# A change to a kernel

A Trainium2 kernel in raw Bass. Each change is traced through the code before it is run; then its result is given, and at the end why.

## The inputs

From the reference program:

~~~python
D_MODEL = 2048
BATCH = 1
SEQ = 512
DEPTH = 1
DEC_BATCH = 8
DEC_SEQ = 1
PAST_LEN = 4096
PAGE_SIZE = 128
GLA_HEADS = 4
GLA_KEY_W = D_MODEL // 2
GLA_VAL_W = D_MODEL
GLA_DK = GLA_KEY_W // GLA_HEADS
GLA_DV = GLA_VAL_W // GLA_HEADS
GLA_RANK = 16
GLA_GATE_NORM = 16.0
GLA_CHUNK = 64
GMLP_W = D_MODEL // 2
GMLP_GROUPS = 4
GMLP_DG = GMLP_W // GMLP_GROUPS
GMLP_CHUNK = 128
N_MEM = 256
XA_HEADS = 4
XA_W = D_MODEL // 2
XA_DH = XA_W // XA_HEADS
N_BRANCH = 3
PEER_HEADS = 8
PEER_KEY_DIM = 256
PEER_HALF = PEER_KEY_DIM // 2
N_KEYS = 128
N_EXPERTS = N_KEYS * N_KEYS
PEER_TOPK = 16
PEER_BLOCK = 128
EPS = 1e-6
IN_SIZES = (GLA_KEY_W, GLA_KEY_W, GLA_VAL_W, GLA_VAL_W, GLA_RANK, GMLP_W, GMLP_W, XA_W, N_BRANCH * D_MODEL)
IN_COLS = GLA_KEY_W * 2 + GLA_VAL_W * 2 + GLA_RANK + GMLP_W * 2 + XA_W + N_BRANCH * D_MODEL
kernel_name = "hybrid_gla_gmlp_peer_decode_step"
~~~

The reference program's inputs, by name, type and shape:

~~~text
x_prompt: float32 [1, 512, 2048]
x_sample: float32 [8, 1, 2048]
mem_prompt: float32 [1, 256, 2048]
state_gla: float32 [1, 8, 4, 256, 512]
cache_mem_k: float32 [1, 8, 256, 4, 256]
cache_mem_v: float32 [1, 8, 256, 4, 256]
norm_mix_g: float32 [1, 2048]
w_in: float32 [1, 2048, 15376]
b_gate: float32 [1, 6144]
w_alpha_up: float32 [1, 16, 1024]
b_alpha: float32 [1, 1024]
gla_norm_g: float32 [1, 2048]
gmlp_ln_g: float32 [1, 1024]
gmlp_ln_b: float32 [1, 1024]
gmlp_w_s: float32 [1, 4, 128, 128]
gmlp_b_s: float32 [1, 4, 128]
mem_norm_g: float32 [1, 2048]
w_mem_kv: float32 [1, 2048, 2048]
w_br_gla: float32 [1, 2048, 2048]
w_br_gmlp: float32 [1, 1024, 2048]
w_br_xattn: float32 [1, 1024, 2048]
w_out: float32 [1, 2048, 2048]
norm_ffn_g: float32 [1, 2048]
peer_w_q: float32 [1, 2048, 2048]
peer_sub_k1: float32 [1, 8, 128, 128]
peer_sub_k2: float32 [1, 8, 128, 128]
peer_u: float32 [1, 16384, 2048]
peer_v: float32 [1, 16384, 2048]
norm_final_g: float32 [2048]
~~~

## The kernel

This version passes the check below. Parts that the changes do not touch are left out, as marked.

~~~python
from contextlib import ExitStack
from dataclasses import dataclass
import numpy as np
import concourse.bass as bass
from concourse import mybir
from concourse.alu_op_type import AluOpType as ALU
ACT = mybir.ActivationFunctionType
AX = mybir.AxisListType
F32 = mybir.dt.float32
F32R = mybir.dt.float32r
U32 = mybir.dt.uint32
P = 128
D = 2048
KT = D // P
TP = 512
TS = 8
TN = TP + TS
MEM = 256
EPS = 1e-6
HEADS = 4
DK = 256
DV = 512
RANK = 16
CH = 128
NCH = TP // CH
SUB = 32
GATE_NORM = 16.0
CLAMP = float(np.exp(40.0))
# ... lines 29 to 41 left out
GP = 2 * CH
WA = GP + TS
WB = GP
HALF = WA // 2
WZ = WA + WB
N_MEM0 = 0
N_XQ = 16
N_Q = N_XQ + 8
N_K = N_Q + 8
N_V = N_K + 8
N_LOW = N_V + 16
N_GU = N_LOW + 1
N_GV = N_GU + 8
N_R = N_GV + 8
N_G = N_R + 16
N_BA = N_G + 48
N_BC = N_BA + 16
N_BB = N_BC + 8
N_OUT = N_BB + 8
N_WQ = N_OUT + 16
N_END = N_WQ + 16
N_U0 = N_R + 12
N_UNITS = N_U0 + 4 * TS
N_UEND = N_END + NU
C_MIX, C_FFN, C_MEM, C_BG, C_BA, C_GLA = 0, 16, 32, 48, 96, 104
NCOLS = 120
SBUF0 = 16512
# ... lines 69 to 77 stand in the diff
    b: int
    w: int
    units: int
# ... lines 81 to 85 left out
    def samples(self):
        return self.b == 0
GA = Group(0, WA, 3, 0, 0, 0, 0)
GB = Group(1, WB, 2, 3, 2, HEADS, WA)
def unit(u):
    return (CH, slice(u * CH, (u + 1) * CH)) if u < 2 else (TS, slice(GP, WA))
def mixer_kernel(nc, ins, outs):
    ctx = ExitStack()
    with ctx:
        def sb(name, shape, dt, at):
            return nc.alloc_sbuf_tensor_at("sb_" + name, shape, dt, offset=SBUF0 + at)
        def sem(name):
            return ctx.enter_context(nc.semaphore(name))
        def dram(name, shape):
            return nc.dram_tensor("dram_" + name, shape, F32).ap()
        ident = sb("ident", [P, P], F32, 0)
        ones = sb("ones", [P, P], F32, 512)
        tri = sb("tri", [P, P], F32, 1024)
        pcols = sb("pcols", [P, NCOLS], F32, 1536)
# ... lines 105 to 114 left out
        R_RAW = 9344
        raw = sb("raw", [P, 3, D], F32, R_RAW)
        R_M = R_RAW + 3 * 8192
        R_SM = R_M + 97792
        R_P = R_SM + 3808
# ... lines 120 to 131 left out
        bra = sb("bra", [P, KT, WA], F32, R_M)
        state = sb("state", [P, 8, DV], F32, R_M + 16896)
        bcum = sb("bcum", [P, 8, GP], F32, R_M + 33280)
        gx = bcum
        gy = sb("gy", [P, 8, GP], F32, R_M + 41472)
        qe = sb("qe", [P, 8, CH], F32, R_M + 41472)
        kd = sb("kd", [P, 8, CH], F32, R_M + 45568)
        eb = sb("eb", [P, 8, CH], F32, R_M + 49664)
        ki = sb("ki", [P, 2, 8, CH], F32, R_M + 53760)
        kdtok = sb("kdtok", [P, 1024], F32, R_M + 61952)
        w_up = sb("w_up", [RANK, 1024], F32, R_M + 61952)
        scores_t = sb("scores_t", [P, HEADS, CH], F32, R_M + 66048)
# ... lines 144 to 147 left out
        vtok = sb("vtok", [P, D], F32, R_M + 86528)
        norm_a = sb("norm_a", [P, HEADS, CH], F32, R_M + 94720)
        low = sb("low", [RANK, GP], F32, R_M + 94720)
        keep = sb("keep", [P, GP], F32, R_M + 96768)
# ... lines 152 to 161 left out
        os_ = sb("os_", [P, KT, TS], F32, R_SM + 1280)
        sqs = sb("sqs", [P, KT, TS], F32, R_SM + 1792)
        norm_s = sb("norm_s", [P, HEADS, TS], F32, R_SM + 2304)
# ... lines 165 to 169 left out
        qk = sb("qk", [P, HEADS, TS], F32, R_P + 67072)
# ... lines 171 to 175 left out
        rs = bra[:, :, GP:WA]
# ... lines 177 to 201 left out
        x1 = sb("x1", [P, KT, WA], F32, R_M)
        h2 = sb("h2", [P, KT, WA], F32, R_M + 16896)
        stage = [sb("stage0", [P, D], F32, R_M + 33792), sb("stage1", [P, D], F32, R_M + 41984)]
# ... lines 205 to 211 stand in the diff
        sc = [sb("sc0", [P, PH, 2, NK], F32, R_P + 57344), sb("sc1", [P, PH, 2, NK], F32, R_P + 49152),
              sb("sc_s", [P, PH, 2, NK], F32, R_P + 49152),
              sb("sc2", [P, PH, 2, NK], F32, R_M + 75264), sb("sc3", [P, PH, 2, NK], F32, R_RAW + 16384)]
        R_S = R_P + 65536
# ... lines 216 to 225 left out
        sums = sb("sums", [P, 16], F32, R_S + 4928)
# ... lines 227 to 254 left out
        squares = sb("squares", [P, D], F32, R_RAW + 8192)
        htok2 = sb("htok2", [TS, D], F32, R_RAW)
        psum = ctx.enter_context(nc.psum_tensor("psum", [P, 8, 512], F32))
# ... lines 258 to 261 left out
        state_dram = dram("state", [P, 8, DV])
# ... lines 263 to 276 left out
        out_ready = sem("out_ready")
        evac_done = sem("evac_done")
        z_stored = [sem(f"z_stored{i}") for i in range(4)]
        squares_ready = sem("squares_ready")
        SQUARES_GLA, SQUARES_Y = 6, 11
        sums_ready = sem("sums_ready")
        spread_ready = sem("spread_ready")
        root_in = sem("root_in")
        root_out = sem("root_out")
        ROOTS_GLA, ROOTS_SP, ROOTS_X1, ROOTS_Y = (3, 7), (6, 12), (9, 14), 15
        normed = sem("normed")
# ... lines 288 to 317 left out
        low_loaded = sem("low_loaded")
        up_ready = sem("up_ready")
        up_read = sem("up_read")
        gx_ready = sem("gx_ready")
        gy_ready = sem("gy_ready")
        bcum_ready = sem("bcum_ready")
        chunk_loaded = sem("chunk_loaded")
        eb_ready = sem("eb_ready")
        qe_ready = sem("qe_ready")
        kd_in = sem("kd_in")
        kd_exp = sem("kd_exp")
        kd_ready = sem("kd_ready")
        sub_in = sem("sub_in")
        sub_exp = sem("sub_exp")
        sub_ready = sem("sub_ready")
        sub_scored = sem("sub_scored")
        sc_ready = sem("sc_ready")
        rows_turned = sem("rows_turned")
        rows_tok = sem("rows_tok")
        kd_turned = sem("kd_turned")
        kd_tok = sem("kd_tok")
        o_ready = sem("o_ready")
        o_summed = sem("o_summed")
        o_normed = sem("o_normed")
        o_read = sem("o_read")
        kv_ready = sem("kv_ready")
        kv_read = sem("kv_read")
        state_done = sem("state_done")
        state_stored = sem("state_stored")
        vc_loaded = sem("vc_loaded")
        rc_loaded = sem("rc_loaded")
        st_in = [sem(f"st_in{i}") for i in range(2)]
        st_out = [sem(f"st_out{i}") for i in range(2)]
# ... lines 351 to 356 left out
        os_ready = sem("os_ready")
# ... lines 358 to 363 left out
        stage_stored = [sem("stage_stored0"), sem("stage_stored1")]
# ... lines 365 to 423 left out
        def products(pe, slot, acts, kts, w0, bank, ntok, ready=None):
# ... lines 425 to 443 left out
        def place_b(n):
            return BLOCKS_B.index(n)
        def raw_use_b(k):
            return RAW_A[k % 3] + k // 3 + 1
        def load_b(sp, k):
            if k >= len(BLOCKS_B):
                return
            if k < 3:
# ... lines 452 to 465 stand in the diff
            last.then_inc(out_ready, 1)
        PLAIN = [(N_MEM0, N_XQ, ACT.Copy, MEM), (N_XQ, N_LOW, ACT.Copy, WA), (N_LOW, N_GU, ACT.Copy, WA),
                 (N_GU, N_GV, ACT.Gelu, WA), (N_GV, N_R, ACT.Gelu, WA), (N_R, N_R + 4, ACT.Silu, WZ), (N_R + 4, N_R + 8, ACT.Silu, WZ), (N_R + 8, N_U0, ACT.Silu, WZ),
                 (N_U0, N_G, ACT.Silu, WZ),
# ... lines 470 to 511 left out
        def row_of(rows, s, half=0):
# ... lines 513 to 908 left out
        def pe_project(pe):
            for n0, n1, func, ntok in PLAIN:
# ... lines 911 to 946 left out
                    seg_loop(pe, n0 + ATT_MAX, n1, body)
                    continue
# ... lines 949 to 977 stand in the diff
            return range(g.c0, g.c0 + 2)
# ... lines 979 to 991 stand in the diff
            for c in chunks(g)[:-1]:
                sp.wait_ge(kd_ready, c + 1)
                sp.wait_ge(sub_ready, 4 * c + 4)
                sp.wait_ge(qe_ready, c + 2)
                load_chunk(sp, c + 1, ((qc, N_Q, 8), (kc, N_K, 8)), chunk_loaded)
# ... lines 997 to 1004 stand in the diff
                sp.dma_start(dst[:], z[n:n + k, :, t0:t0 + CH].rearrange("n p t -> p n t")).then_inc(loaded, 16)
        def rc_of(c):
            return bra[:, :, cols(c)]
        def pool_gla(pool):
            for k in range(2):
                pool.wait_ge(st_out[k], 16 * TS * HEADS // 2)
            pool.wait_ge(st_read, TS * HEADS)
            pool.wait_ge(evac_done, N_BA)
# ... lines 1013 to 1015 left out
            nc.gpsimd.memset(keep[:].rearrange("p (c t) -> p c t", t=CH)[:, :, 0:1], 0.0).then_inc(pool_made, 1)
            pool.wait_ge(bcum_ready, 1)
            for c in chunks(GA):
                b = bcum[:, :, cols(c)]
                if c > 0:
                    pool.wait_ge(kd_turned, c)
# ... lines 1022 to 1042 stand in the diff
                    pe.wait_ge(sub_ready, 4 * c + i + 1)
                    if i == 0 and c > 0:
                        pe.wait_ge(sc_ready, c)
# ... lines 1046 to 1066 left out
                for h in range(HEADS):
                    for j in range(4):
                        at = psum[:, h, j * P:(j + 1) * P]
# ... lines 1070 to 1076 left out
                for f in range(8):
                    if f >= 2:
                        pe.wait_ge(kv_read, 8 * c + f - 1)
                    nc.tensor.matmul(psum[:, 5 + f % 2, :], kdtok[:, f * P:(f + 1) * P],
                                     vtok[:, (f // 2) * DV:(f // 2 + 1) * DV], start=True, stop=True).then_inc(kv_ready, 1)
                pe.wait_ge(squares_ready, SQUARES_GLA + c + 2)
                pe.wait_ge(root_in, ROOTS_GLA[g.b] + c + 1)
                for h in range(HEADS):
                    for j in range(4):
                        last = nc.tensor.matmul(psum[:, 7, h * CH:(h + 1) * CH], ones[:], vc[:, 4 * h + j, :],
# ... lines 1087 to 1097 stand in the diff
                nc.scalar.activation(gy[:, 4 * k:4 * k + 4], gy[:, 4 * k:4 * k + 4], ACT.Exp, scale=-1.0)
# ... lines 1099 to 1108 stand in the diff
                nc.scalar.activation(ki[:, i % 2, :, 0:rows_of(i)], ki[:, i % 2, :, 0:rows_of(i)], ACT.Exp,
                                     scale=1.0 / GATE_NORM).then_inc(sub_exp, 1)
            def exps_ahead(c):
                sub_exps(c, 0)
                sub_exps(c, 1)
                act.wait_ge(kd_in, c + 1)
                nc.scalar.activation(kd[:], kd[:], ACT.Exp, scale=1.0 / GATE_NORM).then_inc(kd_exp, 1)
            exps_ahead(g.c0)
            for c in chunks(g):
# ... lines 1118 to 1125 left out
                act.wait_ge(rows_turned, c + 5)
                if c > 0:
                    act.wait_ge(kv_ready, 8 * c)
                nc.scalar.activation(vtok[:].rearrange("p (b f) -> p b f", b=4), psum[:, 0:4, :], ACT.Copy).then_inc(rows_tok, 1)
                if c + 1 < g.c0 + 2:
                    exps_ahead(c + 1)
                act.wait_ge(o_ready, c + 1)
                nc.scalar.activation(vc[:].rearrange("p (h j) t -> p h (j t)", h=4), psum[:, 0:4, :],
# ... lines 1134 to 1158 stand in the diff
                dve.drain()
# ... lines 1160 to 1187 stand in the diff
                if 4 * c + i >= 2:
                    dve.wait_ge(sub_scored, 4 * c + i - 1)
                nc.vector.tensor_tensor(qi[:, i % 2], bcum[:, :, t0 + i * SUB:t0 + (i + 1) * SUB],
                                        mid.to_broadcast([P, 8, SUB]), ALU.subtract)
                nc.vector.tensor_tensor(ki[:, i % 2, :, 0:rows], mid.to_broadcast([P, 8, rows]),
                                        bcum[:, :, t0:t0 + rows], ALU.subtract)
                dve.drain().then_inc(sub_in, 1)
            def sub_products(c, i):
                rows = rows_of(i)
                dve.wait_ge(sub_exp, 4 * c + i + 1)
                nc.vector.scalar_tensor_tensor(out=qi[:, i % 2], in0=qi[:, i % 2], scalar=CLAMP,
                                               in1=qc[:, :, i * SUB:(i + 1) * SUB], op0=ALU.min, op1=ALU.mult)
                nc.vector.scalar_tensor_tensor(out=ki[:, i % 2, :, 0:rows], in0=ki[:, i % 2, :, 0:rows], scalar=CLAMP,
                                               in1=kc[:, :, 0:rows], op0=ALU.min, op1=ALU.mult)
                dve.drain().then_inc(sub_ready, 1)
            def products_ahead(c):
                dve.wait_ge(chunk_loaded, 32 * (c + 1))
                sub_products(c, 0)
                sub_products(c, 1)
                dve.wait_ge(kd_exp, c + 1)
# ... lines 1208 to 1216 stand in the diff
                if c > 0:
                    dve.wait_ge(o_ready, c)
                nc.vector.scalar_tensor_tensor(out=qe[:], in0=qc[:], scalar=DK ** -0.5, in1=eb[:], op0=ALU.mult,
# ... lines 1220 to 1229 stand in the diff
                    sl = slice(i * SUB, (i + 1) * SUB)
                    nc.vector.tensor_tensor(scores_t[0:rows, :, sl],
                                            psum[0:rows, 4, :].rearrange("p (h t) -> p h t", h=HEADS)[:, :, sl],
                                            tri[0:rows, sl].unsqueeze(1).to_broadcast([rows, HEADS, SUB]), ALU.mult)
                dve.drain().then_inc(sc_ready, 1)
# ... lines 1235 to 1243 stand in the diff
                    nc.vector.scalar_tensor_tensor(out=state[:, f, :], in0=state[:, f, :], scalar=eb[:, f, CH - 1:CH],
                                                   in1=psum[:, 5 + f % 2, :], op0=ALU.mult, op1=ALU.add).then_inc(kv_read, 1)
# ... lines 1246 to 1256 stand in the diff
                v4 = vc[:].rearrange("p (h j) t -> p h j t", h=HEADS)
                nc.vector.tensor_tensor(v4, psum[:, 0:4, :].rearrange("p h (j t) -> p h j t", j=4),
# ... lines 1259 to 1264 stand in the diff
            if g.samples:
                sp.dma_start(kvt[:], z[0:16, :, 0:MEM].rearrange("n p t -> p n t")).then_inc(kvt_loaded, 16)
            else:
                sp.dma_start(kvt[:, 0:8, :], z[0:8, :, 0:MEM].rearrange("n p t -> p n t")).then_inc(kvt_loaded, 16)
                sp.dma_start(vmem[:], outs["mem_v"].rearrange("(m p) f -> p m f", p=P)).then_inc(kvt_loaded, 16)
# ... lines 1270 to 1277 left out
        def pe_attention(pe, g):
            h0 = g.h0
            def scores(h):
                if h >= 2:
                    pe.wait_ge(att_exp, h0 + h)
                for tt in range(2):
                    for dt in range(2):
                        last = nc.tensor.matmul(psum[:, 2 * (h % 2), tt * MEM:(tt + 1) * MEM],
                                                xq[:, 2 * h + dt, tt * P:(tt + 1) * P], kvt[:, 2 * h + dt, :],
                                                start=(dt == 0), stop=(dt == 1))
                last.then_inc(att_scores, 1)
# ... lines 1289 to 1360 left out
        def dve_attention(dve, g, beside=lambda k: None):
# ... lines 1362 to 1414 left out
        def sp_merge(sp, n0, n1, gates=(True, True)):
# ... lines 1416 to 1548 left out
        def dve_spatial(dve, g, beside=lambda k: None):
# ... lines 1550 to 1852 left out
        N_ROWS = V_S + TS + 1
# ... lines 1854 to 2410 left out
        def _(sp):
# ... lines 2412 to 2421 left out
            sp_merge(sp, N_BB, N_OUT - 2)
            sp_merge(sp, N_OUT - 2, N_OUT, gates=(False, True))
# ... lines 2424 to 2430 stand in the diff
            sp_merge_b(sp, N_BA, N_BC)
            sp_spatial(sp, GB)
# ... lines 2433 to 2436 left out
            sp.wait_ge(state_stored, 32)
# ... lines 2438 to 2442 left out
        def _(act):
# ... lines 2444 to 2446 left out
            act.wait_ge(o_normed, 3)
# ... lines 2448 to 2450 left out
            act_merge(act, N_BC, N_BB)
            act_spatial(act, GA)
# ... lines 2453 to 2459 stand in the diff
            act_attention(act, GB)
            act_spatial(act, GB)
# ... lines 2462 to 2465 left out
        def _(dve):
# ... lines 2467 to 2478 left out
            gone = [0]
            def beside(k, limit=N_ROWS):
# ... lines 2481 to 2488 stand in the diff
            dve_spatial(dve, GB, beside)
            dve_merge_b(dve, N_BB, N_OUT, beside, (2, 1))
# ... lines 2491 to 2497 left out
        def _(pe):
# ... lines 2499 to 2501 left out
            pe_merge(pe, N_BA, N_BC, of_a, range(KT), ready=lambda kt: wait_piece(pe, kt, 9))
# ... lines 2503 to 2507 left out
            pe.wait_ge(br_hi, BR_A)
            pe.wait_ge(br_lo, BR_A)
# ... lines 2510 to 2516 stand in the diff
            pe.wait_ge(br_hi, BR_A + HEADS)
            pe_merge_b(pe, N_BC, N_BB, brb)
            pe_spatial(pe, GB)
# ... lines 2520 to 2530 left out
def lay_out(inputs):
# ... lines 2532 to 2543 left out
    q, k, v, r, low, gu, gv, xq, g = [w[:, cuts[i]:cuts[i + 1]] for i in range(9)]
    low = np.concatenate([low, np.zeros((D, P - RANK), w.dtype)], 1)
# ... lines 2546 to 2551 left out
    cols = np.concatenate([a("norm_mix_g")[0], a("norm_ffn_g")[0], a("mem_norm_g")[0],
# ... lines 2553 to 2574 left out
_OUTS = [("y_prompt", (TP, D)), ("y_sample", (TS, D)), ("gla_p", (HEADS, DK, DV)), ("gla_s", (TS, HEADS, DK, DV)),
# ... lines 2576 to 2581 left out
    ins = {k[3:]: nc.dram_tensor(k, v.shape, mybir.dt.from_np(v.dtype), kind="ExternalInput").ap() for k, v in arrays.items()}
    outs = {k: nc.dram_tensor(f"out_{k}", shape, F32, kind="ExternalOutput").ap() for k, shape in _OUTS}
# ... lines 2584 to 2590 left out
~~~

## The check

Each version is built for the chip and then run in the instruction-level simulator with its race detector on. The run must end, and the outputs must be finite and agree with the reference within bounds. A version can fail by a data race, a semaphore race, a deadlock, NaN or inf, wrong values, a read of memory that it has not written, or a refusal by the build. The simulator fills memory that was never written with NaN and refuses most reads of bytes that still belong to an earlier tile.

## Change 1, to the kernel above

~~~diff
--- before.py
+++ after.py
@@ -69,9 +69,12 @@
 def outputs_before(n):
     return n + max(0, min(n, N_OUT) - N_BC)
 OUTS_A = outputs_before(N_END)
-BLOCKS_B = tuple(range(N_XQ, N_R)) + tuple(range(N_BA, N_END))
+PROJECTIONS_B = (N_LOW,) + tuple(range(N_Q, N_LOW)) + tuple(range(N_GU, N_R)) + tuple(range(N_XQ, N_Q))
+BLOCKS_B = PROJECTIONS_B + tuple(range(N_BA, N_END))
 def out_b(n):
-    return OUTS_A + (n - N_XQ if n <= N_R else N_R - N_XQ + outputs_before(n) - N_BA)
+    return OUTS_A + (PROJECTIONS_B.index(n) if n < N_R else N_R - N_XQ + outputs_before(n) - N_BA)
+def done_b(n):
+    return out_b(n) + 1 if n < N_R else out_b(n + 1)
 OUTS_U = out_b(N_END)
 @dataclass(frozen=True)
 class Group:
@@ -205,7 +208,18 @@
         pq = sb("pq", [P, KT, WA], F32, R_M + 50176)
         keys = sb("keys", [P, PH, 2, NK], F32, R_M + 67072)
         sq2 = sb("sq2", [P, WA], F32, R_SM)
-        hxb2 = sb("hxb2", [P, KT, WB], F32, R_M + 75264)
+        hxb2 = sb("hxb2", [P, KT, WB], F32, R_M + 80384)
+        ki_b = sb("ki_b", [P, 8, CH], F32, R_M + 53760)
+        w_up_b = sb("w_up_b", [RANK, 1024], F32, R_M + 57856)
+        kc_b = sb("kc_b", [P, 8, CH], F32, R_M + 57856)
+        kdtok_b = sb("kdtok_b", [P, 1024], F32, R_M + 57856)
+        scores_b = sb("scores_b", [P, HEADS, CH], F32, R_M + 61952)
+        qi_b = sb("qi_b", [P, 2, 8, SUB], F32, R_M + 64000)
+        qc_b = sb("qc_b", [P, 8, CH], F32, R_M + 66048)
+        vc_b = sb("vc_b", [P, KT, CH], F32, R_M + 70144)
+        vtok_b = sb("vtok_b", [P, D], F32, R_M + 70144)
+        norm_b = sb("norm_b", [P, HEADS, CH], F32, R_M + 78336)
+        low_b = sb("low_b", [RANK, GP], F32, R_M + 78336)
         ring = [sb(f"ring{i}", [P, D], F32, R_P + 8192 * i) for i in range(RING)]
         htok = sb("htok", [P, D], F32, R_P + 49152)
         acc = sb("acc", [P, D], F32, R_P + 57344)
@@ -452,14 +466,14 @@
                 sp.wait_ge(hi_ready, N_END)
                 sp.wait_ge(lo_ready, N_END)
             else:
-                sp.wait_ge(out_ready, out_b(BLOCKS_B[k - 3] + 1))
+                sp.wait_ge(out_ready, done_b(BLOCKS_B[k - 3]))
             sp.dma_start(raw[:, k % 3, :], ins["wstream"][BLOCKS_B[k]]).then_inc(raw_landed[k % 3], 16)
         def bank_b(q):
-            return psum[:, q % 4, 0:WB]
+            return psum[:, 6 + q % 2 if q < out_b(N_BA) else q % 4, 0:WB]
         def products_b(pe, n, q, acts, kts, w0):
             k = place_b(n)
             pe.wait_ge(raw_landed[k % 3], 16 * raw_use_b(k))
-            pe.wait_ge(evac_done, q - 3)
+            pe.wait_ge(evac_done, q - (1 if q < out_b(N_BA) else 3))
             for i, kt in enumerate(kts):
                 last = nc.tensor.matmul(bank_b(q), raw[:, k % 3, w0 + i * P:w0 + (i + 1) * P], acts[:, kt, 0:WB],
                                         start=(i == 0), stop=(i == len(kts) - 1))
@@ -949,29 +963,14 @@
                 seg_loop(pe, n0, n1, body)
         Z_A = ((N_BA + 1) // 2, N_BA // 2, 0, 0)
         def z_slot(n):
-            return (n - N_XQ) % 4
+            return place_b(n) % 4
         Z_B = tuple(Z_A[k] + len(range(k, N_R - N_XQ, 4)) for k in range(4))
         def z_buffer(n):
             return (zst, gt)[z_slot(n) // 2][:, z_slot(n) % 2, 0:WB]
         def z_use_b(n):
-            return Z_A[z_slot(n)] + (n - N_XQ) // 4 + 1
+            return Z_A[z_slot(n)] + place_b(n) // 4 + 1
         def func_of(n):
             return [func for n0, n1, func, _ in PLAIN if n0 <= n < n1][0]
-        def sp_project_b(sp):
-            for n in range(N_XQ, N_R):
-                load_b(sp, place_b(n) + 3)
-                sp.wait_ge(evac_done, out_b(n + 1))
-                sp.dma_start(z[n, :, WA:WZ], z_buffer(n)).then_inc(z_stored[z_slot(n)], 16)
-        def act_project_b(act):
-            for n in range(N_XQ, N_R):
-                act.wait_ge(out_ready, out_b(n + 1))
-                if z_use_b(n) > 1:
-                    act.wait_ge(z_stored[z_slot(n)], 16 * (z_use_b(n) - 1))
-                nc.scalar.activation(z_buffer(n), bank_b(out_b(n)), func_of(n)).then_inc(evac_done, 1)
-        def pe_project_b(pe):
-            pe.wait_ge(normed, 14)
-            for n in range(N_XQ, N_R):
-                products_b(pe, n, out_b(n), hxb2, range(KT), 0)
         def rows_of(i):
             return (32, 64, 128, 128)[i]
         def chunks(g):
@@ -979,13 +978,10 @@
         def cols(c):
             return slice(c % 2 * CH, (c % 2 + 1) * CH)
         def sp_gla(sp, g):
-            for k in range(4 if g.b else 2):
-                sp.wait_ge(z_stored[k], 16 * (Z_B if g.b else Z_A)[k])
+            for k in range(2):
+                sp.wait_ge(z_stored[k], 16 * Z_A[k])
             sp.wait_ge(cache_used, 2 * TS)
             sp.dma_start(low[:], z[N_LOW, 0:RANK, g.z0:g.z0 + GP]).then_inc(low_loaded, 16)
-            if g.b:
-                sp.dma_start(w_up[:], ins["w_up"]).then_inc(low_loaded, 16)
-                sp.dma_start(state[:], state_dram[:]).then_inc(rc_loaded, 16)
             load_chunk(sp, g.c0, ((qc, N_Q, 8), (kc, N_K, 8)), chunk_loaded)
             sp.dma_start(bra[:, :, 0:g.w], z[N_R:N_G, :, g.z0:g.z0 + g.w].rearrange("n p t -> p n t")).then_inc(rc_loaded, 16)
             load_chunk(sp, g.c0, ((vc, N_V, 16),), vc_loaded)
@@ -997,8 +993,7 @@
                 sp.wait_ge(o_normed, c + 2)
                 load_chunk(sp, c + 1, ((vc, N_V, 16),), vc_loaded)
             sp.wait_ge(state_done, g.c0 + 2)
-            dst = outs["gla_p"].rearrange("h (k p) v -> p (h k) v", p=P) if g.b else state_dram[:]
-            sp.dma_start(dst, state[:]).then_inc(state_stored, 16)
+            sp.dma_start(state_dram[:], state[:]).then_inc(state_stored, 16)
         def load_chunk(sp, c, what, loaded):
             t0 = c // 2 * WA + cols(c).start
             for dst, n, k in what:
@@ -1022,21 +1017,18 @@
                 nc.gpsimd.tensor_tensor(kd[:], b[:, :, CH - 1:CH].to_broadcast([P, 8, CH]), b,
                                         ALU.subtract).then_inc(kd_in, 1)
         def pe_gla(pe, g):
-            pe.wait_ge(evac_done, out_b(N_BA) if g.b else N_BA)
-            pe.wait_ge(low_loaded, 80 if g.b else 48)
+            pe.wait_ge(evac_done, N_BA)
+            pe.wait_ge(low_loaded, 48)
             for f in range(8):
                 nc.tensor.matmul(psum[:, f, 0:GP], w_up[:, f * P:(f + 1) * P], low[:], start=True,
                                  stop=True).then_inc(up_ready, 1)
-            pe.wait_ge(up_read, 8 * g.b + 8)
-            if g.samples:
-                pe.wait_ge(squares_ready, SQUARES_GLA + 1)
-                for h in range(HEADS):
-                    for j in range(4):
-                        last = nc.tensor.matmul(psum[:, 7, h * TS:(h + 1) * TS], ones[:], sqs[:, 4 * h + j, :],
-                                                start=(j == 0), stop=(j == 3))
-                last.then_inc(o_summed, 1)
-            else:
-                pe.wait_ge(rc_loaded, 48)
+            pe.wait_ge(up_read, 8)
+            pe.wait_ge(squares_ready, SQUARES_GLA + 1)
+            for h in range(HEADS):
+                for j in range(4):
+                    last = nc.tensor.matmul(psum[:, 7, h * TS:(h + 1) * TS], ones[:], sqs[:, 4 * h + j, :],
+                                            start=(j == 0), stop=(j == 3))
+            last.then_inc(o_summed, 1)
             for c in chunks(g):
                 for i in range(4):
                     rows = rows_of(i)
@@ -1087,11 +1079,10 @@
                                                 start=(j == 0), stop=(j == 3))
                 last.then_inc(o_summed, 1)
         def act_gla(act, g):
-            if g.samples:
-                act.wait_ge(os_ready, 1)
-                nc.scalar.activation(sqs[:], os_[:], ACT.Square).then_inc(squares_ready, 1)
+            act.wait_ge(os_ready, 1)
+            nc.scalar.activation(sqs[:], os_[:], ACT.Square).then_inc(squares_ready, 1)
             for k in range(2):
-                act.wait_ge(gx_ready, 2 * g.b + 3 + k)
+                act.wait_ge(gx_ready, 3 + k)
                 nc.scalar.activation(gy[:, 4 * k:4 * k + 4], gx[:, 4 * k:4 * k + 4], ACT.Abs)
             act.drain()
             for k in range(2):
@@ -1099,10 +1090,9 @@
             act.drain()
             for k in range(2):
                 nc.scalar.activation(gy[:, 4 * k:4 * k + 4], gy[:, 4 * k:4 * k + 4], ACT.Ln, bias=1.0).then_inc(gy_ready, 1)
-            if g.samples:
-                act.wait_ge(root_in, ROOTS_GLA[0] + 1)
-                nc.scalar.activation(norm_s[:], norm_s[:], ACT.Sqrt).then_inc(root_out, 1)
-            act.wait_ge(bcum_ready, g.b + 1)
+            act.wait_ge(root_in, ROOTS_GLA[0] + 1)
+            nc.scalar.activation(norm_s[:], norm_s[:], ACT.Sqrt).then_inc(root_out, 1)
+            act.wait_ge(bcum_ready, 1)
             def sub_exps(c, i):
                 act.wait_ge(sub_in, 4 * c + i + 1)
                 nc.scalar.activation(qi[:, i % 2], qi[:, i % 2], ACT.Exp, scale=1.0 / GATE_NORM)
@@ -1134,25 +1124,23 @@
                                      ACT.Square).then_inc(squares_ready, 1)
                 act.wait_ge(root_in, ROOTS_GLA[g.b] + c + 2)
                 nc.scalar.activation(norm_a[:], norm_a[:], ACT.Sqrt).then_inc(root_out, 1)
-        def dve_gla(dve, g, beside=lambda k: None):
-            if g.samples:
-                for k in range(2):
-                    dve.wait_ge(st_out[k], 16 * TS * HEADS // 2)
+        def dve_gla(dve, g):
+            for k in range(2):
+                dve.wait_ge(st_out[k], 16 * TS * HEADS // 2)
             for f in range(8):
-                dve.wait_ge(up_ready, 8 * g.b + f + 2)
+                dve.wait_ge(up_ready, f + 2)
                 nc.vector.tensor_scalar(gx[:, f, :], psum[:, f, 0:GP], pcols[:, C_BA + f:C_BA + f + 1], None,
                                         ALU.add).then_inc(up_read, 1)
                 if f % 4 == 3:
                     dve.drain().then_inc(gx_ready, 1)
-            beside(3)
-            dve.wait_ge(rc_loaded, 48 if g.b else 16)
+            dve.wait_ge(rc_loaded, 16)
             for kt in range(KT):
                 last = nc.vector.tensor_scalar(bra[:, kt, 0:g.w], bra[:, kt, 0:g.w], pcols[:, C_GLA + kt:C_GLA + kt + 1], None,
                                                ALU.mult)
             dve.drain()
             dve.wait_ge(pool_made, 2)
             for k in range(2):
-                dve.wait_ge(gy_ready, 2 * g.b + 2 + k)
+                dve.wait_ge(gy_ready, 2 + k)
                 q = slice(4 * k, 4 * k + 4)
                 nc.vector.scalar_tensor_tensor(out=gx[:, q], in0=gx[:, q], scalar=0.0, in1=gy[:, q], op0=ALU.min,
                                                op1=ALU.subtract)
@@ -1160,28 +1148,19 @@
                 for f in range(4 * k, 4 * k + 4):
                     nc.vector.tensor_tensor_scan(bcum[:, f, :], keep[:], gx[:, f, :], 0.0, ALU.mult, ALU.add)
             dve.drain().then_inc(bcum_ready, 1)
-            if g.samples:
-                dve.wait_ge(o_summed, 1)
-                nc.vector.tensor_scalar(norm_s[:], psum[:, 7, 0:HEADS * TS].rearrange("p (h t) -> p h t", h=HEADS), 1.0 / DV, EPS,
-                                        ALU.mult, ALU.add).then_inc(root_in, 1)
-                dve.wait_ge(root_out, ROOTS_GLA[0] + 1)
-                nc.vector.reciprocal(norm_s[:], norm_s[:])
-                dve.drain()
-                nc.vector.tensor_tensor(sqs[:].rearrange("p (h j) s -> p h j s", h=HEADS),
-                                        os_[:].rearrange("p (h j) s -> p h j s", h=HEADS),
-                                        norm_s[:].unsqueeze(2).to_broadcast([P, HEADS, 4, TS]), ALU.mult)
-                dve.drain()
-                nc.vector.tensor_tensor(rs, rs, sqs[:], ALU.mult).then_inc(o_normed, 1)
-                nc.vector.memset(scores_t[:], 0.0)
-                dve.drain()
-            else:
-                nc.vector.memset(scores_t[:], 0.0)
-                dve.drain()
-            def kd_exponents(c):
-                b = bcum[:, :, cols(c)]
-                dve.wait_ge(kd_turned, c)
-                nc.vector.tensor_tensor(kd[:], b[:, :, CH - 1:CH].to_broadcast([P, 8, CH]), b,
-                                        ALU.subtract).then_inc(kd_in, 1)
+            dve.wait_ge(o_summed, 1)
+            nc.vector.tensor_scalar(norm_s[:], psum[:, 7, 0:HEADS * TS].rearrange("p (h t) -> p h t", h=HEADS), 1.0 / DV, EPS,
+                                    ALU.mult, ALU.add).then_inc(root_in, 1)
+            dve.wait_ge(root_out, ROOTS_GLA[0] + 1)
+            nc.vector.reciprocal(norm_s[:], norm_s[:])
+            dve.drain()
+            nc.vector.tensor_tensor(sqs[:].rearrange("p (h j) s -> p h j s", h=HEADS),
+                                    os_[:].rearrange("p (h j) s -> p h j s", h=HEADS),
+                                    norm_s[:].unsqueeze(2).to_broadcast([P, HEADS, 4, TS]), ALU.mult)
+            dve.drain()
+            nc.vector.tensor_tensor(rs, rs, sqs[:], ALU.mult).then_inc(o_normed, 1)
+            nc.vector.memset(scores_t[:], 0.0)
+            dve.drain()
             def sub_exponents(c, i):
                 rows, t0 = rows_of(i), cols(c).start
                 mid = bcum[:, :, t0 + i * SUB + SUB // 2 - 1:t0 + i * SUB + SUB // 2]
@@ -1208,9 +1187,6 @@
                 nc.vector.tensor_tensor(kd[:], kd[:], kc[:], ALU.mult).then_inc(kd_ready, 1)
             sub_exponents(g.c0, 0)
             sub_exponents(g.c0, 1)
-            if g.b:
-                kd_exponents(g.c0)
-            beside(3)
             products_ahead(g.c0)
             for c in chunks(g):
                 dve.wait_ge(eb_ready, c + 1)
@@ -1220,10 +1196,8 @@
                                                op1=ALU.mult).then_inc(qe_ready, 1)
                 sub_exponents(c, 2)
                 sub_exponents(c, 3)
-                beside(3)
                 sub_products(c, 2)
                 sub_products(c, 3)
-                beside(1)
                 dve.wait_ge(sub_scored, 4 * c + 4)
                 for i in range(4):
                     rows = rows_of(i)
@@ -1235,9 +1209,6 @@
                 if c + 1 < g.c0 + 2:
                     sub_exponents(c + 1, 0)
                     sub_exponents(c + 1, 1)
-                    if g.b:
-                        kd_exponents(c + 1)
-                beside(3)
                 dve.wait_ge(o_ready, c + 1)
                 for f in range(8):
                     dve.wait_ge(kv_ready, 8 * c + f + 1)
@@ -1246,11 +1217,9 @@
                 dve.drain().then_inc(state_done, 1)
                 if c + 1 < g.c0 + 2:
                     products_ahead(c + 1)
-                beside(1)
                 dve.wait_ge(o_summed, c + 2)
                 nc.vector.tensor_scalar(norm_a[:], psum[:, 7, :].rearrange("p (h t) -> p h t", h=HEADS), 1.0 / DV, EPS,
                                         ALU.mult, ALU.add).then_inc(root_in, 1)
-                beside(1)
                 dve.wait_ge(root_out, ROOTS_GLA[g.b] + c + 2)
                 nc.vector.reciprocal(norm_a[:], norm_a[:])
                 dve.drain()
@@ -1259,6 +1228,297 @@
                                         norm_a[:].unsqueeze(2).to_broadcast([P, HEADS, 4, CH]), ALU.mult).then_inc(o_read, 1)
                 dve.drain()
                 nc.vector.tensor_tensor(rc_of(c), rc_of(c), vc[:], ALU.mult).then_inc(o_normed, 1)
+        PE_AT = {3: ("up",), 20: ("sub0", 2), 23: ("sub2", 2), 26: ("sub3", 2), 28: ("kd", 2), 35: ("v", 2), 36: ("o", 2),
+                 37: ("kv", 2), 39: ("sub0", 3), 40: ("sums", 2), 43: ("sub2", 3), 45: ("sub3", 3), 47: ("kd_v", 3), 48: ("o", 3),
+                 49: ("kv", 3), 51: ("sums", 3)}
+        ACT_AT = {5: ("gate",), 10: ("ahead_eb", 2), 21: ("sub2", 2), 24: ("sub3", 2), 29: ("kdtok", 2), 32: ("ahead", 3),
+                  35: ("vtok", 2), 38: ("squares_eb", 2), 41: ("root", 2), 42: ("sub2", 3), 44: ("sub3", 3), 47: ("kdtok_vtok", 3),
+                  50: ("squares", 3), 52: ("root", 3)}
+        SP_AT = {1: ("low",), 4: ("r",), 18: ("qk", 2), 30: ("q", 3), 34: ("v", 2), 38: ("k", 3), 43: ("v", 3), 53: ("state",)}
+        def stored_b(sp, n):
+            for k in range(4):
+                sp.wait_ge(z_stored[k], 16 * (Z_A[k] + len(range(k, n, 4))))
+        def sp_step_b(sp, step, c=2):
+            if step == "low":
+                sp.wait_ge(stage_stored[0], 64)
+                sp.wait_ge(stage_stored[1], 48)
+                stored_b(sp, 1)
+                sp.dma_start(low_b[:], z[N_LOW, 0:RANK, WA:WZ]).then_inc(low_loaded, 16)
+                sp.dma_start(w_up_b[:], ins["w_up"]).then_inc(low_loaded, 16)
+                sp.dma_start(state[:], state_dram[:]).then_inc(rc_loaded, 16)
+            if step == "r":
+                sp.dma_start(bra[:, :, 0:WB], z[N_R:N_G, :, WA:WZ].rearrange("n p t -> p n t")).then_inc(rc_loaded, 16)
+            if step == "qk":
+                stored_b(sp, 17)
+                sp.wait_ge(up_ready, 17)
+                load_chunk(sp, c, ((qc_b, N_Q, 8), (kc_b, N_K, 8)), chunk_loaded)
+            if step == "q":
+                sp.wait_ge(sub_ready, 4 * c)
+                sp.wait_ge(qe_ready, c + 1)
+                load_chunk(sp, c, ((qc_b, N_Q, 8),), chunk_loaded)
+            if step == "k":
+                sp.wait_ge(kv_ready, 8 * c)
+                load_chunk(sp, c, ((kc_b, N_K, 8),), chunk_loaded)
+            if step == "v":
+                if c == 2:
+                    stored_b(sp, 33)
+                else:
+                    sp.wait_ge(o_normed, c + 1)
+                load_chunk(sp, c, ((vc_b, N_V, 16),), vc_loaded)
+            if step == "state":
+                sp.wait_ge(state_done, 4)
+                sp.dma_start(outs["gla_p"].rearrange("h (k p) v -> p (h k) v", p=P), state[:]).then_inc(state_stored, 16)
+        def sp_project_b(sp):
+            for k, n in enumerate(PROJECTIONS_B):
+                load_b(sp, k + 3)
+                sp.wait_ge(evac_done, out_b(n) + 1)
+                sp.dma_start(z[n, :, WA:WZ], z_buffer(n)).then_inc(z_stored[z_slot(n)], 16)
+                if k in SP_AT:
+                    sp_step_b(sp, *SP_AT[k])
+        def ki_of(i):
+            return ki_b[:, :, (0, 32, 0, 0)[i]:(32, 96, 128, 128)[i]]
+        def pe_step_b(pe, step, c=2):
+            def sub(i):
+                rows = rows_of(i)
+                pe.wait_ge(sub_ready, 4 * c + i + 1)
+                if i == 0:
+                    pe.wait_ge(sc_ready, c)
+                    if c > 2:
+                        pe.wait_ge(kv_read, 8 * c)
+                for h in range(HEADS):
+                    for dt in range(2):
+                        last = nc.tensor.matmul(psum[0:rows, 4, h * CH + i * SUB:h * CH + (i + 1) * SUB],
+                                                ki_of(i)[:, 2 * h + dt, :], qi_b[:, i % 2, 2 * h + dt, :],
+                                                start=(dt == 0), stop=(dt == 1))
+                last.then_inc(sub_scored, 1)
+            if step == "up":
+                pe.wait_ge(low_loaded, 80)
+                for f in range(8):
+                    nc.tensor.matmul(psum[:, f // 2, f % 2 * GP:(f % 2 + 1) * GP], w_up_b[:, f * P:(f + 1) * P], low_b[:],
+                                     start=True, stop=True).then_inc(up_ready, 1)
+            if step == "sub0":
+                sub(0)
+                sub(1)
+            if step == "sub2":
+                sub(2)
+            if step == "sub3":
+                sub(3)
+            if step in ("kd", "kd_v"):
+                pe.wait_ge(kd_ready, c + 1)
+                pe.wait_ge(sc_ready, c + 1)
+                if c > 2:
+                    pe.wait_ge(root_in, ROOTS_GLA[1] + c + 1)
+                for f in range(8):
+                    last = nc.tensor.transpose(psum[:, 4 + f // 4, (f % 4) * P:(f % 4 + 1) * P], kd[:, f, :], ident[:])
+                last.then_inc(kd_turned, 1)
+            if step in ("v", "kd_v"):
+                pe.wait_ge(vc_loaded, 16 * (c + 1))
+                pe.wait_ge(up_read, 16)
+                pe.wait_ge(o_read, c)
+                for f in range(KT):
+                    last = nc.tensor.transpose(psum[:, f // 4, (f % 4) * P:(f % 4 + 1) * P], vc_b[:, f, :], ident[:])
+                last.then_inc(rows_turned, 1)
+            if step == "o":
+                pe.wait_ge(rc_loaded, 48)
+                pe.wait_ge(state_done, c)
+                pe.wait_ge(qe_ready, c + 2)
+                pe.wait_ge(rows_tok, c + 4)
+                for h in range(HEADS):
+                    for j in range(4):
+                        at = psum[:, h, j * P:(j + 1) * P]
+                        nc.tensor.matmul(at, vtok_b[:, h * DV + j * P:h * DV + (j + 1) * P], scores_b[:, h, :],
+                                         start=True, stop=False)
+                        for dt in range(2):
+                            last = nc.tensor.matmul(at, state[:, 2 * h + dt, j * P:(j + 1) * P],
+                                                    qe[:, 2 * h + dt, :], start=False, stop=(dt == 1))
+                last.then_inc(o_ready, 1)
+            if step == "kv":
+                pe.wait_ge(kd_tok, c + 1)
+                for f in range(8):
+                    if f >= 2:
+                        pe.wait_ge(kv_read, 8 * c + f - 1)
+                    nc.tensor.matmul(psum[:, 4 + f % 2, :], kdtok_b[:, f * P:(f + 1) * P],
+                                     vtok_b[:, (f // 2) * DV:(f // 2 + 1) * DV], start=True, stop=True).then_inc(kv_ready, 1)
+            if step == "sums":
+                pe.wait_ge(squares_ready, SQUARES_GLA + c + 2)
+                pe.wait_ge(kv_read, 8 * c + 8)
+                for h in range(HEADS):
+                    for j in range(4):
+                        last = nc.tensor.matmul(psum[:, 5, h * CH:(h + 1) * CH], ones[:], vc_b[:, 4 * h + j, :],
+                                                start=(j == 0), stop=(j == 3))
+                last.then_inc(o_summed, 1)
+        def pe_project_b(pe):
+            pe.wait_ge(normed, 14)
+            for k, n in enumerate(PROJECTIONS_B):
+                products_b(pe, n, out_b(n), hxb2, range(KT), 0)
+                if k in PE_AT:
+                    pe_step_b(pe, *PE_AT[k])
+        def act_step_b(act, step, c=2):
+            def sub_exps(i):
+                act.wait_ge(sub_in, 4 * c + i + 1)
+                nc.scalar.activation(qi_b[:, i % 2], qi_b[:, i % 2], ACT.Exp, scale=1.0 / GATE_NORM)
+                nc.scalar.activation(ki_of(i), ki_of(i), ACT.Exp, scale=1.0 / GATE_NORM).then_inc(sub_exp, 1)
+            if step == "gate":
+                for k in range(2):
+                    act.wait_ge(gx_ready, 5 + k)
+                    nc.scalar.activation(gy[:, 4 * k:4 * k + 4], gx[:, 4 * k:4 * k + 4], ACT.Abs)
+                act.drain()
+                for k in range(2):
+                    nc.scalar.activation(gy[:, 4 * k:4 * k + 4], gy[:, 4 * k:4 * k + 4], ACT.Exp, scale=-1.0)
+                act.drain()
+                for k in range(2):
+                    nc.scalar.activation(gy[:, 4 * k:4 * k + 4], gy[:, 4 * k:4 * k + 4], ACT.Ln, bias=1.0).then_inc(gy_ready, 1)
+            if step in ("ahead", "ahead_eb"):
+                sub_exps(0)
+                sub_exps(1)
+                act.wait_ge(kd_in, c + 1)
+                nc.scalar.activation(kd[:], kd[:], ACT.Exp, scale=1.0 / GATE_NORM).then_inc(kd_exp, 1)
+            if step == "sub2":
+                sub_exps(2)
+            if step == "sub3":
+                sub_exps(3)
+            if step in ("kdtok", "kdtok_vtok"):
+                act.wait_ge(kd_turned, c + 1)
+                act.wait_ge(sub_ready, 4 * c + 4)
+                nc.scalar.activation(kdtok_b[:].rearrange("p (b f) -> p b f", b=2), psum[:, 4:6, :], ACT.Copy).then_inc(kd_tok, 1)
+            if step in ("vtok", "kdtok_vtok"):
+                act.wait_ge(rows_turned, c + 5)
+                nc.scalar.activation(vtok_b[:].rearrange("p (b f) -> p b f", b=4), psum[:, 0:4, :], ACT.Copy).then_inc(rows_tok, 1)
+            if step in ("squares", "squares_eb"):
+                act.wait_ge(o_ready, c + 1)
+                act.wait_ge(kv_ready, 8 * c + 8)
+                nc.scalar.activation(vc_b[:].rearrange("p (h j) t -> p h (j t)", h=4), psum[:, 0:4, :],
+                                     ACT.Square).then_inc(squares_ready, 1)
+            if step == "root":
+                act.wait_ge(root_in, ROOTS_GLA[1] + c + 2)
+                nc.scalar.activation(norm_b[:], norm_b[:], ACT.Sqrt).then_inc(root_out, 1)
+            if step in ("ahead_eb", "squares_eb"):
+                e = c + (step == "squares_eb")
+                if e > 2:
+                    act.wait_ge(qe_ready, e + 1)
+                    act.wait_ge(state_done, e)
+                nc.scalar.activation(eb[:], bcum[:, :, cols(e)], ACT.Exp, scale=1.0 / GATE_NORM).then_inc(eb_ready, 1)
+        def act_project_b(act):
+            for k, n in enumerate(PROJECTIONS_B):
+                act.wait_ge(out_ready, out_b(n) + 1)
+                if z_use_b(n) > 1:
+                    act.wait_ge(z_stored[z_slot(n)], 16 * (z_use_b(n) - 1))
+                nc.scalar.activation(z_buffer(n), bank_b(out_b(n)), func_of(n)).then_inc(evac_done, 1)
+                if k in ACT_AT:
+                    act_step_b(act, *ACT_AT[k])
+        def dve_project_b(dve, beside):
+            def sub_exponents(c, i):
+                rows, t0 = rows_of(i), cols(c).start
+                mid = bcum[:, :, t0 + i * SUB + SUB // 2 - 1:t0 + i * SUB + SUB // 2]
+                dve.wait_ge(sub_scored, 4 * c + (0, 0, 2, 3)[i])
+                nc.vector.tensor_tensor(qi_b[:, i % 2], bcum[:, :, t0 + i * SUB:t0 + (i + 1) * SUB],
+                                        mid.to_broadcast([P, 8, SUB]), ALU.subtract)
+                nc.vector.tensor_tensor(ki_of(i), mid.to_broadcast([P, 8, rows]), bcum[:, :, t0:t0 + rows], ALU.subtract)
+                dve.drain().then_inc(sub_in, 1)
+            def kd_exponents(c):
+                b = bcum[:, :, cols(c)]
+                dve.wait_ge(kd_turned, c)
+                nc.vector.tensor_tensor(kd[:], b[:, :, CH - 1:CH].to_broadcast([P, 8, CH]), b,
+                                        ALU.subtract).then_inc(kd_in, 1)
+            def sub_products(c, i):
+                rows = rows_of(i)
+                dve.wait_ge(sub_exp, 4 * c + i + 1)
+                nc.vector.scalar_tensor_tensor(out=qi_b[:, i % 2], in0=qi_b[:, i % 2], scalar=CLAMP,
+                                               in1=qc_b[:, :, i * SUB:(i + 1) * SUB], op0=ALU.min, op1=ALU.mult)
+                nc.vector.scalar_tensor_tensor(out=ki_of(i), in0=ki_of(i), scalar=CLAMP,
+                                               in1=kc_b[:, :, 0:rows], op0=ALU.min, op1=ALU.mult)
+                dve.drain().then_inc(sub_ready, 1)
+            def products_ahead(c):
+                dve.wait_ge(chunk_loaded, 32 * (c + 1))
+                sub_products(c, 0)
+                sub_products(c, 1)
+                dve.wait_ge(kd_exp, c + 1)
+                nc.vector.tensor_tensor(kd[:], kd[:], kc_b[:], ALU.mult).then_inc(kd_ready, 1)
+                dve.wait_ge(eb_ready, c + 1)
+                dve.wait_ge(o_ready, c)
+                nc.vector.scalar_tensor_tensor(out=qe[:], in0=qc_b[:], scalar=DK ** -0.5, in1=eb[:], op0=ALU.mult,
+                                               op1=ALU.mult).then_inc(qe_ready, 1)
+            def scores(c, rows):
+                sub_exponents(c, 2)
+                beside(rows[0])
+                sub_products(c, 2)
+                beside(rows[1])
+                sub_exponents(c, 3)
+                beside(rows[2])
+                sub_products(c, 3)
+                beside(rows[3])
+                dve.wait_ge(sub_scored, 4 * c + 4)
+                for i in range(4):
+                    n = rows_of(i)
+                    sl = slice(i * SUB, (i + 1) * SUB)
+                    nc.vector.tensor_tensor(scores_b[0:n, :, sl],
+                                            psum[0:n, 4, :].rearrange("p (h t) -> p h t", h=HEADS)[:, :, sl],
+                                            tri[0:n, sl].unsqueeze(1).to_broadcast([n, HEADS, SUB]), ALU.mult)
+                dve.drain().then_inc(sc_ready, 1)
+            def new_state(c):
+                dve.wait_ge(o_ready, c + 1)
+                for f in range(8):
+                    dve.wait_ge(kv_ready, 8 * c + f + 1)
+                    nc.vector.scalar_tensor_tensor(out=state[:, f, :], in0=state[:, f, :], scalar=eb[:, f, CH - 1:CH],
+                                                   in1=psum[:, 4 + f % 2, :], op0=ALU.mult, op1=ALU.add).then_inc(kv_read, 1)
+                dve.drain().then_inc(state_done, 1)
+            def normed_out(c):
+                dve.wait_ge(o_summed, c + 2)
+                nc.vector.tensor_scalar(norm_b[:], psum[:, 5, :].rearrange("p (h t) -> p h t", h=HEADS), 1.0 / DV, EPS,
+                                        ALU.mult, ALU.add).then_inc(root_in, 1)
+                beside(2)
+                dve.wait_ge(root_out, ROOTS_GLA[1] + c + 2)
+                nc.vector.reciprocal(norm_b[:], norm_b[:])
+                dve.drain()
+                v4 = vc_b[:].rearrange("p (h j) t -> p h j t", h=HEADS)
+                nc.vector.tensor_tensor(v4, psum[:, 0:4, :].rearrange("p h (j t) -> p h j t", j=4),
+                                        norm_b[:].unsqueeze(2).to_broadcast([P, HEADS, 4, CH]), ALU.mult).then_inc(o_read, 1)
+                dve.drain()
+                nc.vector.tensor_tensor(rc_of(c), rc_of(c), vc_b[:], ALU.mult).then_inc(o_normed, 1)
+            beside(7)
+            for f in range(8):
+                dve.wait_ge(up_ready, (f | 1) + 10)
+                nc.vector.tensor_scalar(gx[:, f, :], psum[:, f // 2, f % 2 * GP:(f % 2 + 1) * GP], pcols[:, C_BA + f:C_BA + f + 1],
+                                        None, ALU.add).then_inc(up_read, 1)
+                if f % 4 == 3:
+                    dve.drain().then_inc(gx_ready, 1)
+            beside(3)
+            dve.wait_ge(rc_loaded, 48)
+            for kt in range(KT):
+                nc.vector.tensor_scalar(bra[:, kt, 0:WB], bra[:, kt, 0:WB], pcols[:, C_GLA + kt:C_GLA + kt + 1], None, ALU.mult)
+            for k in range(2):
+                dve.wait_ge(gy_ready, 4 + k)
+                q = slice(4 * k, 4 * k + 4)
+                nc.vector.scalar_tensor_tensor(out=gx[:, q], in0=gx[:, q], scalar=0.0, in1=gy[:, q], op0=ALU.min,
+                                               op1=ALU.subtract)
+                dve.drain()
+                for f in range(4 * k, 4 * k + 4):
+                    nc.vector.tensor_tensor_scan(bcum[:, f, :], keep[:], gx[:, f, :], 0.0, ALU.mult, ALU.add)
+            nc.vector.memset(scores_b[:], 0.0)
+            dve.drain().then_inc(bcum_ready, 1)
+            sub_exponents(2, 0)
+            sub_exponents(2, 1)
+            kd_exponents(2)
+            beside(28)
+            products_ahead(2)
+            beside(6)
+            scores(2, (3, 4, 3, 4))
+            beside(6)
+            sub_exponents(3, 0)
+            sub_exponents(3, 1)
+            kd_exponents(3)
+            beside(16)
+            new_state(2)
+            beside(2)
+            products_ahead(3)
+            beside(3)
+            normed_out(2)
+            scores(3, (2, 2, 2, 2))
+            beside(6)
+            new_state(3)
+            beside(4)
+            normed_out(3)
+            beside(16)
         def sp_attention_first(sp, g):
             sp.wait_ge(o_normed, 3 + 2 * g.b)
             sp.dma_start(xq[:], z[N_XQ:N_Q, :, g.z0:g.z0 + GP].rearrange("n p t -> p n t")).then_inc(xq_loaded, 16)
@@ -2424,7 +2684,7 @@
             sp_vn_out(sp)
             sp_out(sp)
             sp_project_b(sp)
-            sp_gla(sp, GB)
+            stored_b(sp, N_R - N_XQ)
             sp_attention_first(sp, GB)
             load_gate_b(sp, 0)
             load_gate_b(sp, 1)
@@ -2453,7 +2713,6 @@
             act_merge(act, N_BB, N_OUT)
             act_out(act)
             act_project_b(act)
-            act_gla(act, GB)
             act_soft(act, 0)
             act_gelu(act, 0)
             act_gelu(act, 1)
@@ -2481,8 +2740,7 @@
                 for _ in range(min(k, limit - gone[0])):
                     gone[0] += 1
                     next(rows, None)
-            beside(95)
-            dve_gla(dve, GB, beside)
+            dve_project_b(dve, beside)
             dve_merge_b(dve, N_BA, N_BC, beside, (2,))
             dve_attention(dve, GB, beside)
             dve_merge_b(dve, N_BC, N_BB, beside, (2, 1))
@@ -2510,7 +2768,6 @@
             pe_merge(pe, N_BB, N_OUT, of_br2, range(8))
             pe_out(pe)
             pe_project_b(pe)
-            pe_gla(pe, GB)
             pe.wait_ge(o_normed, 5)
             pe_merge_b(pe, N_BA, N_BC, bra)
             pe_attention(pe, GB)
~~~

### Trace

1. The hunks, in order.
- Block order: `PROJECTIONS_B` is low, q, k, v, gu, gv, xq. `out_b` takes its index and `done_b` replaces `out_b(n + 1)`.
- Buffers: `hxb2` moves to R_M+80384; the `_b` buffers appear in 53760..80384.
- `bank_b` gives banks 6 and 7 to projections, with `evac_done` at q-1.
- `z_slot` and `z_use_b` go by `place_b`.
- The GLA functions lose their group B arms.
- Step tables and `*_step_b` interleave GLA of B with its projections; DVE gets `dve_project_b`.
- The main lists drop the `*_gla(…, GB)` calls.

2. Indices. The constants give N_XQ=16, N_Q=24, N_LOW=56, N_GU=57, N_R=73. `PROJECTIONS_B` has 1+32+16+8=57 entries: low k=0, q 1..8, k 9..16, v 17..32, gu and gv 33..48, xq 49..56. `out_b(N_BA)` is OUTS_A+57, so counting stays continuous. `done_b(n)` for n<N_R is its own index plus one. `stored_b(1)`, `(17)`, `(33)` and `(57)` cover low, q and k, v, and all. Each slot's store is awaited by ACT before the buffer's next use, so no later store can fill a count early.

3. Bytes from R_M. `ki_b` 53760..57856; `w_up_b`, `kc_b`, `kdtok_b` 57856..61952; `scores_b` ..64000; `qi_b` ..66048; `qc_b` ..70144; `vc_b` and `vtok_b` ..78336; `norm_b` and `low_b` ..80384; `hxb2` 16*256*4=16384, ..96768, where `keep` begins and ends at 97792, the region's end. No space fault. `hxb2` overlapped `sc2` before and still does. Its writer is left out, so the order for 91648..96768 rests on unseen lines.

4. Do early loads hit live group A data? `state` lies on `h2`, `bcum` and `gy` on the stages, `ki_b` and `qc_b` on `pq` and `keys`. The "low" step waits `stage_stored` 64 and 48, then `low_loaded` reaches PE, `up_ready` DVE, `gx_ready` ACT. PE reads of `h2`, `pq`, `keys` precede `pe_project_b` in PE's program order, and the Trainium skill states that matmuls complete in order. Whether four and three stage stores are issued by then is in left-out lines.

5. The gate. `w_up` products go to `psum[:, f // 2, ...]`, two 256-column halves per bank, banks 0..3. DVE waits `(f | 1) + 10`: group A's `f + 2` shows one earlier increment, so 9 stand before B and 11 means f=1 is done. Both halves of a bank are written before it is read, which rules out the collision the Trainium skill describes. "qk" overwrites `w_up_b` after `up_ready` 17, all eight. `gx_ready` 5, 6 and `gy_ready` 4, 5 equal the old B values. `rc_loaded` 48 is 16 from A, plus state and r.

6. `ki_b` is single. Sub 0 takes columns 0..32, sub 1 32..96, subs 2 and 3 all from 0. The DVE waits `4 * c + (0, 0, 2, 3)[i]`: for c=2 they are 8, 8, 10, 11. Sub 2 follows both early scores and sub 3 follows sub 2's. `qi_b` alternates under waits at least as strict as it needs. Closed.

7. Shared bytes, chunk 2. `kdtok_b` replaces `kc_b` after `kd_turned` 3 and `sub_ready` 12; the kd product that reads `kc_b` precedes `kd_ready`. "k" for c=3 waits `kv_ready` 24, all readers of `kdtok_b`. `vtok_b` replaces `vc_b` after `rows_turned` 7. Squares replace it after `o_ready` 3 and `kv_ready` 24, the two readers. DVE rewrites it after `o_summed`, and the next load waits `o_normed` 4. `qc_b` is reloaded after `sub_ready` 12 and `qe_ready` 4, which has one earlier increment as the old `c + 2` waits show.

8. `rows_tok` is waited at `c + 4` on PE while `rows_turned` is at `c + 5`. If both had four earlier increments, the wait would be one short. Group A's wait and the earlier increments are left out, so this stays undecided.

9. Banks 4 and 5. Scores use 4; `sc_ready` 3 comes after DVE's read, then kd transposes use 4 and 5, `kd_tok` after ACT's read, then kv f alternates with `kv_read` 8c+f-1. Sub 0 of chunk 3 waits `kv_read` 24; sums in 5 wait 24. Kd of chunk 3 waits `root_in` 7+3+1=11, which is chunk 2's read of bank 5. Banks 0..3: v of chunk 3 waits `o_read` 3, chunk 2's last read. Accumulation groups sharing a bank run one after another, so a later first_mm clears bits but not finished sums.

10. Can the queues lock? Products k need their raw block and evac k-2. Chunk 2: ACT 10 gives exps and eb; SP 18 loads; DVE multiplies; PE 20 scores; ACT 21 exps sub 2, whose evac needs PE products 21, behind step 20; PE 23; ACT 24; PE 26; PE 28 kd; ACT 29; ACT 32 needs `kd_turned` 3, already given; SP 34; PE 35; ACT 35; PE 36, 37; ACT 38; SP 38. Every need points to an earlier step. Raw loads for the next blocks are issued before each SP step.

11. Chunk 3: PE 39 needs `chunk_loaded` 128 from SP 30 and 38, and exps from ACT 32. DVE's qe needs eb from ACT 38. PE 40 sums, ACT 41 root, then DVE scores(3) with ACT 42, PE 43, ACT 44, PE 45. SP 43 waits `o_normed` 4, which DVE gave before scores(3). PE 47 needs SP 43, ACT 47 follows PE 47, PE 48 follows ACT 47, then PE 49, ACT 50, PE 51, ACT 52, SP 53 after `state_done` 4. No cycle.

12. DVE rows beside. The old total by the end of GLA was 95+24=119. The new calls give 107 before chunk 3's last root wait and 16 after it, 123. ACT waits for nothing from DVE after step 52 within the projections, so any row that needs `act_soft` finds ACT free to reach it.

13. Operands and neighbours. The `norm_b` product and the state update take one PSUM tensor each. Dependent DVE pairs have a drain: stt to scan, reciprocal to product, v4 to rc. The bra scaling loses its drain, but later drains precede `rc_of`. The memset of `scores_b` is drained, and the rows below those that subs 0 and 1 write are not rewritten, so they remain zero. For c=3 its rewrite follows `o_ready` 3.

14. Banks 6 and 7 at the first projection. PE waits `normed` 14 and `evac_done` q-1, so only the last earlier output may still be unread; its bank function is left out. With q%4 or q%8 it would differ from 6+q%2, since neighbouring q differ in parity. After the projections, `pe.wait_ge(o_normed, 5)` guards banks 0..3 for the merge.

15. Weighing. No printed line shows a fault. The riskiest new access is ACT's write of squares into `vc_b`, which is also `vtok_b`; `act.wait_ge(kv_ready, 8 * c + 8)` closes it. What stays open is unseen: the `rows_tok` base, the stage counts, group A's users of banks 6 and 7, and the writer of `hxb2`. The first would show as a data race, the stage counts as a hang. The forecast is a pass.

Verdict before the run: it passes the check (chance of passing: 75 in 100).

### Result

The version passed the check. It also gave the right result on a Trainium2 chip.

## Why change 1 passed

A near version failed with a data race:

~~~text
PsumBankConflict: PSUM bank conflict (core 0): DVE READ(psum) and the earlier PE WRITE(psum) both use PSUM bank 0, partitions 0-31, and nothing orders them: the earlier instruction is PE instruction #13409 and engine DVE is only synchronized with PE instructions through #13408.
Prior Instruction I-14885 :  PE Matmult out=[dt.float32@psum_set+256:[[4096, 128], [1, 256]]] in=[dt.float32@sb_low_b_168_set:[[256, 16], [1, 256]], dt.float32@sb_w_up_b_159_set+128:[[1024, 16], [1, 128]]] start_tensor_calc=True stop_tensor_calc=True tile_size=(32, 128) tile_position=(0, 0)  update:S[up_ready]++1
[cut]
~~~

From that version to this one:

~~~diff
--- before.py
+++ after.py
@@ -1478,5 +1478,5 @@
             beside(7)
             for f in range(8):
-                dve.wait_ge(up_ready, f + 10)
+                dve.wait_ge(up_ready, (f | 1) + 10)
                 nc.vector.tensor_scalar(gx[:, f, :], psum[:, f // 2, f % 2 * GP:(f % 2 + 1) * GP], pcols[:, C_BA + f:C_BA + f + 1],
                                         None, ALU.add).then_inc(up_read, 1)
~~~

The place where the near version broke is the gate product in bank halves. PE writes `psum[:, f // 2, f % 2 * GP:(f % 2 + 1) * GP]`, so matmuls f=0 and f=1 share bank 0, f=2 and f=3 bank 1, and so on. In group A each f had its own bank, `psum[:, f, 0:GP]`, so waiting for the matching matmul was enough.

Nine `up_ready` increments precede group B. `dve.wait_ge(up_ready, (f | 1) + 10)` therefore waits for 11, 11, 13, 13, 15, 15, 17, 17: both halves of the bank are complete before DVE reads either.

The near version's `f + 10` gives 10 at f=0, only the first matmul. The message fits: PE instruction #13409 (I-14885) writes `psum_set+256`, the second half of bank 0, while DVE is synchronized only through #13408. The reader is likely f=0's `tensor_scalar`. Disjoint columns do not help: the message reports the conflict by bank and partitions, and the PSUM skill page states that two engines on one bank and quadrant at once raise `PSUM_COLLISION`, even at disjoint columns. What the near version does on a chip is not shown.

The trace in hindsight. The forecast was right. Step 5 decided it: it counted nine earlier increments, found that 11 means f=1 is done, and named the collision that the line rules out, which is the near version's fault. Step 15 put the most risk on the squares written into `vc_b`; that access is closed as it said, but the near version broke at the line of step 5.

Steps 3, 4, 8, 14 and 15 left doubts on left-out lines: the writer of `hxb2`, the stage stores, the `rows_tok` base and the earlier users of banks 6 and 7. The pass shows that none fails in this check; it does not show which left-out line closes each.

To carry over. When matmul outputs that each had a PSUM bank are packed two to a bank, recount the reader's semaphore wait so that it covers the last write into that bank, not only the half being read.
